# A change to a kernel

A Trainium2 kernel in raw Bass. Each change is traced through the code before it is run; then its result is given, and at the end why.

## The inputs

From the reference program:

~~~python
D_MODEL = 1024
BATCH = 1
SEQ = 512
DEPTH = 1
HEAD_DIM = 64
N_HEADS = 8
N_KV_HEADS = 2
GROUP = N_HEADS // N_KV_HEADS
WINDOW = 128
BLOCK = 128
ATTN_SCALE = HEAD_DIM ** -0.5
ATTN_WIDTH = N_HEADS * HEAD_DIM
KV_WIDTH = N_KV_HEADS * HEAD_DIM
CONV_GROUPS = 8
CONV_WIDTH = CONV_GROUPS * 64
CONV_K = 3
IN_WIDTH = ATTN_WIDTH + 2 * KV_WIDTH + 3 * CONV_WIDTH + 2 * D_MODEL
D_FF = 2816
FFN_CONV_K = 3
NORM_EPS = 1e-5
DEPTH_2 = 2
CHUNK = 64
MIX_WIDTH = D_MODEL
ATT_HEADS = 8
ATT_HEAD_DIM = 64
ATT_WIDTH = ATT_HEADS * ATT_HEAD_DIM
LEFT_CHUNKS = 8
BAND = (LEFT_CHUNKS + 1) * CHUNK
REL_CLIP = 256
RET_HEADS = 4
RET_HEAD_DIM = 128
RET_WIDTH = RET_HEADS * RET_HEAD_DIM
SPLIT_WIDTHS = (ATT_WIDTH, ATT_WIDTH, ATT_WIDTH, ATT_WIDTH,
                RET_WIDTH, RET_WIDTH, RET_WIDTH, RET_WIDTH)
IN_WIDTH_2 = sum(SPLIT_WIDTHS)
EPS = 1e-6
ROPE_BASE = 10000.0
NEG_INF = -1e30
_drawn_inputs = setup_inputs
def setup_inputs(seed=0):
    out = dict(first_inputs(seed))
    for name, value in second_inputs(seed + 1).items():
        if name != "x":
            out[name + "_2"] = value
    return out
def setup_inputs(seed=0):
    import zlib
    import numpy as np
    out = dict(_drawn_inputs(seed))
    spreads = {}
    factors = {'sinks': 7.599, 'ffn_norm': 2.922, 'rel_bias_2': 8.0, 'final_gain_2': 2.867}
    for name, (base, spread) in spreads.items():
        noise = np.random.default_rng([zlib.crc32(name.encode()), seed]).standard_normal(out[name].shape)
        drawn = base * np.exp(spread * noise) if base else spread * noise
        out[name] = __import__('jax').numpy.asarray(drawn.astype(out[name].dtype))
    for name, factor in factors.items():
        out[name] = (out[name] * factor).astype(out[name].dtype)
    return out
~~~

## The kernel

This version passes the check below. Parts that the changes do not touch are left out, as marked.

~~~python
from contextlib import ExitStack
import numpy as np
import concourse.bass as bass
from concourse import mybir
F32 = mybir.dt.float32
F32R = mybir.dt.float32r
I32 = mybir.dt.int32
ALU = mybir.AluOpType
ACT = mybir.ActivationFunctionType
P = 128
SEQ = 512
NB = SEQ // P
D = 1024
KT = D // P
D_FF = 2816
# ... lines 16 to 20 left out
RET_HEADS, RET_DIM = 4, 128
FF_PASSES = FT // 2
IN1, BRANCH, OUT1, UP, DOWN = 0, 34, 42, 50, 94
IN2, OUT2, LAYER_UNITS = 116, 148, 40
UNITS = IN2 + 2 * LAYER_UNITS
LAYERS = 2
# ... lines 27 to 31 left out
ROTATED_TILES = ("q0", "q1", "k0", "k1", "q2", "q3", "k2", "k3")
DOWN_ORDER = [0, 2, 1, 3, 4, 6, 5, 7]
# ... lines 34 to 43 stand in the diff
FIRST_UNITS = 4
def main_bank(u):
    if FIRST_UNITS <= u < FIRST_UNITS + 3:
        return u
    if ATT1 <= u < ATT1 + len(ROUNDS1) + 3:
        return (u - ATT1) % 3
    layer_unit = (u - IN2) % LAYER_UNITS
    if u >= IN2 and THREE_FIRST <= layer_unit < THREE_FIRST + THREE_UNITS:
# ... lines 52 to 58 left out
def shape_constants():
# ... lines 60 to 62 left out
    for h in range(RET_HEADS):
# ... lines 64 to 68 left out
        keys = np.exp((MIDDLE - P * np.arange(STATES)[None, :] - p) * log_g) * RET_DIM ** -0.5
# ... lines 70 to 74 left out
def two_pi_parts(scale):
    rest, parts = 2 * np.pi * scale, []
    for _ in range(5):
        unit = 2.0 ** (np.floor(np.log2(rest)) - 8)
# ... lines 79 to 86 left out
):
# ... lines 88 to 91 left out
    K = 1024
    placed = [base]
# ... lines 94 to 98 left out
    ident = keep("ident", [P, P], F32)
# ... lines 100 to 102 left out
    placed[0] = (placed[0] + 2 * K - 1) // (2 * K) * (2 * K)
# ... lines 104 to 106 left out
    h = keep("h", [P, KT, SEQ], F32)
    x_hi = keep("x_hi", [P, KT, SEQ], F32R)
# ... lines 109 to 119 stand in the diff
    gg = keep("gg", [P, KT], F32)
    sink_cols = keep("sink_cols", [P, 8], F32)
    consts = keep("consts", [P, N_CONSTS], F32)
    peak = keep("peak", [P, 2, 2, 2], F32)
    neg_peak = keep("neg_peak", [P, 2, 2, 2], F32)
    total = keep("total", [P, 2, 2, 2], F32)
    sink_exp = keep("sink_exp", [P, 2, 2, 2], F32)
    share = keep("share", [P, 2, 2, 2], F32)
# ... lines 128 to 131 left out
    def at(name, shape, dt, kb):
        size = int(np.prod(shape[1:])) * 4
        end = region + int(kb * K) + size
        assert end <= 229344, (name, end - 229344)
        return nc.alloc_sbuf_tensor_at(name, shape, dt, offset=region + int(kb * K))
# ... lines 137 to 151 left out
    q1 = at("q1", [P, 4, SEQ], F32, 64)
    k_twice = at("k_twice", [P, 2, SEQ], F32, 72)
# ... lines 154 to 162 stand in the diff
    g_hi = at("g_hi", [P, FT, SEQ], F32R, 0)
    g_lo = at("g_lo", [P, FT, SEQ], F32R, 44)
    up_in = at("up_in", [P, 2, SEQ + 2], F32, 88)
    gate_y = at("gate_y", [P, 2, SEQ], F32, 92.0625)
    val_y = squares
# ... lines 168 to 172 left out
    rv = at("rv", [P, NB, SEQ], F32, 44)
    rel = at("rel", [P, 8, SEQ], F32, 52)
# ... lines 175 to 183 stand in the diff
    decayed = at("decayed", [P, 2, SEQ], F32, 88)
    y_hi = at("y_hi", [P, KT, SEQ], F32R, 8)
# ... lines 186 to 188 left out
    turns_i = nc.alloc_sbuf_tensor_at("turns_i", [P, SEQ], I32, offset=squares_at)
    turns_f = nc.alloc_sbuf_tensor_at("turns_f", [P, SEQ], F32, offset=squares_at + 4 * SEQ)
    out_rows = at("out_rows", [P, NB, D], F32, 28)
    gain_row = at("gain_row", [P, D], F32, 76)
    main = [nc.alloc_psum_tensor(f"main{i}", [P, SEQ], F32) for i in range(4)]
# ... lines 194 to 212 stand in the diff
        return straight_pair[:, n % 2, :]
    def swapped(n):
        return swapped_pair[:, n % 2, :]
    def round_banks(n):
        return (aux[2], main[3]) if n % 2 else (aux[0], aux[1])
    def spans(steps, blocks):
        at, placed = 0, []
        for t, b in steps:
            width = P * len(blocks(b))
# ... lines 222 to 224 left out
    rounds1 = [spans(steps, lambda b: list(range(max(b - 1, 0), b + 1))) for steps in ROUNDS1]
    rounds2 = [spans(steps, lambda b: list(range(b + 1))) for steps in ROUNDS2]
# ... lines 227 to 231 left out
    def block_of(tile, b):
        return tile[:, b * P:(b + 1) * P]
# ... lines 234 to 237 left out
    def sem(name):
        return nc.alloc_semaphore(name)
# ... lines 240 to 282 left out
    peaked = sem("peaked")
# ... lines 284 to 291 stand in the diff
    attn_ready = sem("attn_ready")
# ... lines 293 to 341 left out
    class Steps:
# ... lines 343 to 345 left out
        def then(self, instruction):
            self.n += 1
            instruction.then_inc(self.semaphore, 1)
        def settle(self):
            self.engine.wait_ge(self.semaphore, self.counts.get(self.n, self.n))
# ... lines 351 to 363 left out
    ROWS = IN2 + LAYER_UNITS * (LAYERS - 1) + 32
# ... lines 365 to 370 stand in the diff
        if in_rows(u):
# ... lines 372 to 376 left out
    block_cm = nc.Block()
# ... lines 378 to 384 stand in the diff
        def load(slot, first, second):
            sp.dma_start(raw[:, slot, 0:4, :], first).then_inc(raw_loaded[slot], 16)
            sp.dma_start(raw[:, slot, 4:8, :], second).then_inc(raw_loaded[slot], 16)
        def projection(n, w, c0):
            panel(n, tile_rows(w, 0, 4, c0, 256), tile_rows(w, 4, 4, c0, 256))
        def x_chunk(c):
            sp.dma_start(x_rows[:, :, 256 * c:256 * c + 256],
                         x[0, :, 256 * c:256 * c + 256].rearrange("(b p) d -> p b d", p=P))\
                .then_inc(x_loaded[c], 16)
        def small_loads():
            rows = lambda v: v.rearrange("(t p) -> t p", p=P)
            sp.dma_start(vec_rows[C_BIN:C_FFN, :], rows(b_in[0])).then_inc(vec_loaded, 16)
            sp.dma_start(vec_rows[C_FFN:C_FIN, :], rows(ffn_norm[0])).then_inc(vec_loaded, 16)
            sp.dma_start(vec_rows[C_FIN:C_GAIN, :], rows(final_norm)).then_inc(vec_loaded, 16)
            sp.dma_start(vec_rows[C_GAIN:C_FGAIN, :],
                          norm_gain_2.rearrange("l (t p) -> (l t) p", p=P)).then_inc(vec_loaded, 16)
            sp.dma_start(vec_rows[C_FGAIN:C_CONV, :], rows(final_gain_2)).then_inc(vec_loaded, 16)
# ... lines 402 to 405 left out
            sp.dma_start(sink_cols[:], sinks.to_broadcast((P, 8))).then_inc(vec_loaded, 16)
            sp.dma_start(bias_rows[:], rel_bias_2.rearrange("l h r -> (l h) r")).then_inc(bias_loaded, 16)
# ... lines 408 to 422 left out
        for i in range(2, 17):
            projection(i, w_in[0], IN1_TILES[2 * i] * P)
            if i == 6:
                sp.wait_ge(band_ready, 1)
                sp.dma_start(band_rows, band[:]).then_inc(band_stored, 16)
# ... lines 428 to 432 left out
        with sp.Fori(0, FF_PASSES) as i:
            counts = snapped(sp, [4 * i + UP - 2, 4 * i + UP])
            columns = snapped(sp, [256 * i, 256 * i + D_FF])
            for part in range(2):
                halves = [w_up[0][512 * j:512 * j + 512, bass.ds(columns[part], 256)]
                          .rearrange("(k p) c -> p k c", p=P) for j in range(2)]
                sp.wait_ge(lo_ready, counts[part])
                load((UP // 2 + part) % 2, *halves)
        for i in range(11):
# ... lines 442 to 447 left out
            sp.wait_ge(lo_ready, 2 * n - 2)
            for j in range(2):
                dst = raw[:, n % 2, 4 * j:4 * j + 4, :].rearrange("p (k c) n -> p k (c n)", c=2)
# ... lines 451 to 456 stand in the diff
                             tile_rows(w, 2 * (pair + e), 2, column, 512)).then_inc(raw_loaded[n % 2], 16)
        for layer in range(LAYERS):
            n0 = (IN2 + LAYER_UNITS * layer) // 2
# ... lines 460 to 468 left out
        sp.wait_ge(rotated, 8 * LAYERS)
        sp.dma_start(gain_row[:], final_gain_2.rearrange("(a d) -> a d", a=1).to_broadcast((P, D)))\
            .then_inc(gain_loaded, 16)
        for b in range(NB):
            rows = slice(b * P, (b + 1) * P)
            sp.wait_ge(right_ready, b + 1)
            sp.dma_start(out[0, rows, 512:], out_rows[:, b, 512:]).then_inc(out_stored, 16)
            sp.wait_ge(left_ready, b + 1)
            sp.dma_start(out[0, rows, 0:512], out_rows[:, b, 0:512]).then_inc(out_stored, 16)
        sp.wait_ge(out_stored, 32 * NB)
    @block.tensor
    def _(pe):
        def products(u, bank, rows, right_hi, right_lo, first, last, waits=None):
# ... lines 482 to 522 left out
        def spread_factor(index):
            pe.wait_ge(diagonal_ready, index + 1)
            if index == 3:
                pe.wait_ge(factor_ready, 3)
            spread_diagonal().then_inc(factor_spread, 1)
        def turn_v():
            for b in range(NB):
# ... lines 530 to 557 stand in the diff
                key = keys(t)[:, blocks[0] * P:(blocks[-1] + 1) * P]
# ... lines 559 to 577 stand in the diff
                pe.transpose(main[3][:, 0:P], ident[:], ident[:])
        warm_up(3)
        pe.wait_ge(mix_loaded, 16)
        pe.transpose(aux[3][:, 0:KT], vec_rows[0:KT, :], ident[0:KT, 0:KT]).then_inc(vec_turned, 1)
# ... lines 582 to 612 left out
        for a in range(2):
            done = pe.transpose(aux[0][:, 128 + 66 * a:194 + 66 * a], tap_rows[:, a, :],
                                ident[0:66, 0:66])
# ... lines 616 to 618 left out
        def slot1(r):
            if r == 0:
# ... lines 621 to 635 stand in the diff
                turn_v()
        for u in range(BRANCH, OUT1):
            operands_wait(u)
            if u == BRANCH:
                pe.wait_ge(attn_ready, 4)
                pe.wait_ge(conv_ready, 4)
                pe.wait_ge(mixed_read, len(ROUNDS1))
# ... lines 643 to 683 left out
        for layer in range(LAYERS):
            u0 = IN2 + LAYER_UNITS * layer
            def slot2(r, layer=layer, u0=u0):
                if r == 0 and layer == LAYERS - 1:
                    pe.wait_ge(h_copied, KT)
                for t in range(4):
                    if t in [step[0] for m in rounds_scored(r, ROUNDS2) for step in ROUNDS2[m]]:
# ... lines 691 to 697 stand in the diff
                    pe.wait_ge(ret_decayed, n)
                for b in range(NB):
                    done = pe.matmul(block_of(aux[0], b), block_of(rk[:, head, :], b),
                                     block_of(rq[:, head, :], b), start=True, stop=True)
# ... lines 702 to 820 left out
        for v in range(6):
            pe.wait_ge(lo_ready, ROWS + v + 1)
            for k in (2 * (v % 4), 2 * (v % 4) + 1):
                if v < 4:
                    pe.wait_ge(y_ready, KT * (LAYERS - 1) + k + 1)
# ... lines 826 to 838 left out
    def _(act):
        steps = Steps(act, scalar_step)
# ... lines 841 to 846 left out
        def split(u, loaded=None, done=None):
# ... lines 848 to 853 left out
            act.activation(w_hi[:, u % 4, :, :], raw_unit(u), ACT.Copy).then_inc(hi_ready, 1)
        def input_tile(n, k, gain):
            act.activation(x_hi[:, k, :], h[:, k, :], ACT.Copy, scale=gain).then_inc(x_hi_ready, 1)
            square(n, k)
        def square(n, k, two=False):
# ... lines 859 to 861 left out
            if two:
                if n > 2 * KT + 1:
                    act.wait_ge(final_added, n - 2 * KT - 1)
                act.activation(gained[:, n % 2, :], h[:, k, :], ACT.Square,
                               scale=cols[:, C_FIN + k:C_FIN + k + 1])
            act.activation(squares[:, n % 2, :], h[:, k, :], ACT.Square)\
                .then_inc(sq_ready, 1)
        def norm_root(index, norms):
            act.wait_ge(norm_inverted, index + 1)
            act.activation(r_tok[:, 0:norms, :], r_tok[:, 0:norms, :], ACT.Sqrt).then_inc(root_ready, 1)
        def spread(index, target):
            act.wait_ge(factor_spread, index + 1)
            act.activation(target, aux[3][:], ACT.Copy).then_inc(factor_ready, 1)
        def exps(n, r, spans, soft, sinks=False):
            for half in range(2):
# ... lines 877 to 902 stand in the diff
            act.activation(w_hi[:, u, rows, :], raw[:, u // 2, rows, (u % 2) * P:(u % 2 + 1) * P],
                           ACT.Copy).then_inc(hi_ready if half else half_hi, 1)
        def round_x(k):
            act.wait_ge(x_turned, k + 1)
            act.activation(x_hi[:, k, :], aux[k % 4][:], ACT.Copy, scale=cols[:, C_MIX + k:C_MIX + k + 1])\
# ... lines 908 to 930 left out
        split(6)
# ... lines 932 to 945 stand in the diff
            bias = cols[:, C_BIN + tile:C_BIN + tile + 1]
            if u < 6:
                act.wait_ge(bank_empty, u + 1)
                row = q1[:, u, :] if u < 4 else k_raw[:] if u == 4 else v_raw[:]
                if u == 4:
                    steps.then(act.activation(row, row, ACT.Identity, bias=bias))
                    steps.settle()
# ... lines 953 to 957 left out
                else:
                    act.activation(row, row, ACT.Identity, bias=bias).then_inc(biased, 1)
            if u == 9:
                act.wait_ge(v_turned, 1)
                turned_v = aux[3][:].rearrange("p (b g d) -> p b g d", b=NB, g=2)
                act.activation(v_rows[:], turned_v, ACT.Copy).then_inc(v_ready, 1)
            if u in (10, 11, 16, 17):
                act.wait_ge(bank_empty, u + 1)
                act.activation(cx[:, u % 2, :], cx[:, u % 2, :], ACT.Identity, bias=bias)\
                    .then_inc(biased, 1)
            if u in (11, 12, 17, 18):
# ... lines 969 to 976 stand in the diff
                tile = 8 * g + m
                done = act.activation(gates[:, tile, :], gates[:, tile, :], ACT.Sigmoid,
                                      bias=cols[:, C_BIN + 18 + tile:C_BIN + 19 + tile])
            done.then_inc(gate_ready, 1)
        open_gates(0)
        for u in range(BRANCH, OUT1):
# ... lines 983 to 988 left out
            act.activation(merged_hi[:, m, :], gates[:, m, :], ACT.Copy).then_inc(merged_hi_ready, 1)
# ... lines 990 to 1000 left out
        def finish_value(part, k, count):
            act.wait_ge(g_made, count)
            act.activation(g_hi[:, bass.ds(k, 1), :].rearrange("p k s -> p (k s)"), val_y[:, part, :],
                           ACT.Copy).then_inc(g_hi_ready, 1)
        def feed_forward(i, first):
# ... lines 1006 to 1008 left out
            before, now, after = snapped(act, [2 * i - 1, 2 * i, 2 * i + 1])
# ... lines 1010 to 1013 left out
            for part in range(4):
# ... lines 1015 to 1020 left out
                if not first:
                    act.wait_ge(g_made if part < 2 else g_ready, (before, now)[part % 2])
                if part == 0:
                    steps.settle()
                act.activation((gate_y if part < 2 else val_y)[:, part % 2, :],
                               up_in[:, part % 2, 2:SEQ + 2], ACT.Copy,
                               scale=last_taps[:, 0, part // 2, part % 2:part % 2 + 1])\
# ... lines 1028 to 1042 left out
        for u in range(DOWN, IN2):
# ... lines 1044 to 1051 left out
            if panel in (5, 10):
                n0 = (0 if panel == 5 else 4) + 2 * c
                for n in (n0, n0 + 1):
                    k = DOWN_ORDER[n]
                    act.wait_ge(bank_empty, DOWN + n + 1)
                    act.activation(x_hi[:, k, :], h[:, k, :], ACT.Copy, scale=gg[:, k:k + 1])\
# ... lines 1058 to 1060 left out
                if u >= IN2 - 2:
                    split(u + 4)
# ... lines 1063 to 1069 stand in the diff
                if phase >= 1 and head < RET_HEADS:
                    act.wait_ge(ret_state_made, STATES * n + phase)
                    act.activation(block_of(states(head), phase - 1), aux[1][:, 0:P], ACT.Copy)\
                        .then_inc(ret_state_ready, 1)
                if phase == 0 and 1 <= head <= RET_HEADS:
                    act.wait_ge(ret_read, n)
                    for b in range(NB):
                        done = act.activation(block_of(decayed[:, (head - 1) % 2, :], b),
# ... lines 1078 to 1083 left out
                if phase == 0 and head >= 2:
                    act.wait_ge(ret_turned, n - 1)
                    act.activation(rq[:, head - 2, :], aux[3][:], ACT.Copy).then_inc(ret_normed, 1)
# ... lines 1087 to 1100 left out
            for i in range(32):
                u = u0 + i
                if i == 3:
                    act.wait_ge(root_ready, 3 + layer)
                    for b in range(NB):
# ... lines 1106 to 1109 left out
                        act.activation(v2[:, b, :], main[b][:], ACT.Copy,
                                       scale=r_tok[:, 1 - layer, b:b + 1]).then_inc(bank_empty, 1)
                slot(2 * i)
                if 17 <= i < 25:
                    n = 8 * layer + i - 17
# ... lines 1115 to 1120 stand in the diff
                slot(2 * i + 1)
                if layer == LAYERS - 1 and TURN_H <= i < TURN_H + KT:
                    k = i - TURN_H
                    act.wait_ge(h_turned, k + 1)
                    act.activation(h[:, k, :], aux[k % 2][:], ACT.Copy).then_inc(h_copied, 1)
# ... lines 1126 to 1147 left out
            act.activation(y_hi[:, 7, :], gate2[:, (u0 + 31) % 4, :], ACT.Copy).then_inc(y_hi_ready, 1)
# ... lines 1149 to 1167 left out
        for b in range(NB):
# ... lines 1169 to 1178 left out
            act.activation(out_rows[:, b, 0:512], out_rows[:, b, 0:512], ACT.Copy,
                           scale=r_tok[:, 0, b:b + 1]).then_inc(left_ready, 1)
    @block.vector
    def _(dve):
        steps = Steps(dve, vector_step)
# ... lines 1184 to 1192 left out
        def input_rest(n, k, gain):
            dve.wait_ge(x_hi_ready, n + 1)
            dve.scalar_tensor_tensor(x_lo[:, k, :], h[:, k, :], gain, x_hi[:, k, :].bitcast(F32),
                                     ALU.mult, ALU.subtract).then_inc(x_ready, 1)
        def invert_norm(index, eps, two=False):
            dve.wait_ge(norm_summed, index + 1)
# ... lines 1199 to 1205 left out
            dve.reciprocal(r_tok[:, norms, :], r_tok[:, norms, :]).then_inc(norm_inverted, 1)
        def make_diagonal(which, ready=diagonal_ready):
# ... lines 1208 to 1211 left out
            for b in range(NB):
                done = dve.scalar_tensor_tensor(diag_lo[:, b, :], ident[:], r_tok[:, which, b:b + 1],
                                                diag_hi[:, b, :].bitcast(F32), ALU.mult, ALU.subtract)
            done.then_inc(ready, 1)
        def apply_factor(u, target, scale=None):
            if scale is None:
                dve.tensor_tensor(target, all_banks[main_bank(u)][:], factor[:], ALU.mult).then_inc(bank_empty, 1)
            else:
                dve.scalar_tensor_tensor(target, all_banks[main_bank(u)][:], scale, factor[:], ALU.mult, ALU.mult)\
                    .then_inc(bank_empty, 1)
# ... lines 1222 to 1229 stand in the diff
                        start(t, half), ALU.add, ALU.max, peak[:, n % 2, half, step:step + 1])
                done.then_inc(peaked, 1)
            for half in range(2):
                dve.wait_ge(peaked, 2 * n + half + 1)
                steps_of = slice(0, len(spans))
                dve.tensor_scalar(neg_peak[:, n % 2, half, steps_of], peak[:, n % 2, half, steps_of],
                                  -1.0, None, ALU.mult).then_inc(peak_ready, 1)
        def read_mixed(n, target):
            dve.wait_ge(mixed, n - n % 2 + 2)
# ... lines 1239 to 1258 stand in the diff
            dve.wait_ge(hi_ready if half else half_hi, u + 1)
            rows = slice(4 * half, 4 * half + 4)
# ... lines 1261 to 1299 left out
        dve.tensor_copy(band[:, 0:383], bias_rows[:, 129:512])
        dve.tensor_copy(band[:, 383:BAND], bias_rows[:, 512:513].to_broadcast((16, 256)))
# ... lines 1302 to 1311 stand in the diff
            dve.wait_ge(attn_hi_ready, t + 1)
            dve.tensor_tensor(attn_lo[:, t, :], q1[:, t, :], attn_hi[:, t, :].bitcast(F32),
                              ALU.subtract).then_inc(attn_ready, 1)
        def convolve(t, slot):
# ... lines 1316 to 1327 left out
            for j in (1, 0):
                steps.settle()
                steps.then(dve.scalar_tensor_tensor(conv_f[:], conv_in[:, j:SEQ + j], tap(j), conv_f[:],
                                                    ALU.mult, ALU.add))
            steps.settle()
            dve.scalar_tensor_tensor(conv_f[:], cb[:, slot, :], bias_b, conv_f[:], ALU.add, ALU.mult)\
# ... lines 1334 to 1336 left out
            dve.tensor_tensor(conv_lo[:, t, :], conv_f[:], conv_hi[:, t, :].bitcast(F32),
# ... lines 1338 to 1345 stand in the diff
            target = targets[u] if u < 12 else targets[u - 6] if u < 18 else gates[:, u - 18, :]
# ... lines 1347 to 1349 left out
            if u in (11, 12, 17, 18):
# ... lines 1351 to 1358 stand in the diff
            dve.tensor_tensor(merged_lo[:, m, :], gates[:, m, :], merged_hi[:, m, :].bitcast(F32),
                              ALU.subtract).then_inc(merged_ready, 1)
        for u in range(BRANCH, OUT1):
# ... lines 1362 to 1364 left out
            steps.then(dve.tensor_tensor(gates[:, m, :], main[u % 4][:], gates[:, m, :], ALU.mult))
# ... lines 1366 to 1375 left out
        def add_residual(u, k, bank):
            dve.tensor_tensor(h[:, k, :], bank, h[:, k, :], ALU.add).then_inc(bank_empty, 1)
# ... lines 1378 to 1389 left out
        def convolve_ff(part, bank, tile, pair):
# ... lines 1391 to 1397 left out
            dve.scalar_tensor_tensor(target, up_in[:, part % 2, 0:SEQ], tap(0), target,
                                     ALU.mult, ALU.add).then_inc(up_made, 1)
            if part >= 2:
                dve.wait_ge(up_made, tile)
                dve.wait_ge(silu_ready, pair)
                dve.tensor_tensor(target, target, gate_y[:, part % 2, :], ALU.mult).then_inc(g_made, 1)
# ... lines 1404 to 1409 left out
        def feed_forward(i, first):
            units = snapped(dve, [4 * i + UP + j for j in range(9)])
            tiles = snapped(dve, [4 * i + j for j in range(-1, 4)])
            two_before, before, now, after = snapped(dve, [2 * i + j for j in range(-2, 2)])
# ... lines 1414 to 1454 left out
        def rotary_step(step):
# ... lines 1456 to 1463 left out
            else:
# ... lines 1465 to 1474 left out
                dve.tensor_scalar(cos_t[:], turns_f[:], -1.0, float(np.float32(np.pi / 2)),
                                  ALU.mult, ALU.add).then_inc(angle_ready, 1)
# ... lines 1477 to 1509 left out
        for layer in range(LAYERS):
            u0 = IN2 + LAYER_UNITS * layer
            def slot2(r, layer=layer):
                first = len(ROUNDS1) + len(ROUNDS2) * layer
# ... lines 1514 to 1520 stand in the diff
                           lambda t, half: NO_MAX, soft2)
                for m in rounds_mixed(r, rounds2):
                    read_mixed(first + m, mixed_tile(q2, ROUNDS2[m]))
            def ret_slot(r, layer=layer):
# ... lines 1525 to 1529 left out
                if phase == 0 and head < RET_HEADS:
# ... lines 1531 to 1537 left out
                    dve.tensor_tensor(split_blocks(key_rows(head)), split_blocks(aux[1][:, P:]),
                                      fall.rearrange("p (b o) -> p b o", o=1).to_broadcast((P, STATES, P)),
                                      ALU.mult).then_inc(ret_k_ready, 1)
                    dve.tensor_tensor(rq[:, head, P:], rq[:, head, P:], decay[:, head, P:], ALU.mult)\
                        .then_inc(ret_q_ready, 1)
                if phase == 1 and head >= 1:
# ... lines 1544 to 1547 left out
                    dve.reciprocal(r_tok[:, 0, :], r_tok[:, 0, :]).then_inc(ret_inverted, 1)
# ... lines 1549 to 1577 left out
            for i in range(32):
# ... lines 1579 to 1583 left out
                if i == 7:
                    for b in range(NB):
# ... lines 1586 to 1589 left out
                        dve.tensor_scalar(rv[:, b, :], main[b][:], r_tok[:, 1 - layer, b:b + 1], None,
                                          ALU.mult).then_inc(bank_empty, 1)
# ... lines 1592 to 1663 left out
        for b in range(NB):
# ... lines 1665 to 1670 left out
            dve.reciprocal(r_tok[:, 0, b:b + 1], r_tok[:, 0, b:b + 1]).then_inc(row_inverted, 1)
            dve.wait_ge(row_root, b + 1)
            dve.scalar_tensor_tensor(wide(out_rows[:, b, 512:]), h_rows(1, b), r_tok[:, 0, b:b + 1],
                                     wide(gain_row[:, 512:]), ALU.mult, ALU.mult).then_inc(right_ready, 1)
    @block.gpsimd
    def _(pool):
        steps = Steps(pool, pool_step)
# ... lines 1678 to 1684 left out
        steps.then(pool.affine_select(out=window[:], in_=window[:], compare_op=ALU.is_gt, fill=MASKED,
                                      base=0, pattern=[[1, 256]], channel_multiplier=-1))
        steps.settle()
        steps.then(pool.affine_select(out=window[:], in_=window[:], compare_op=ALU.is_ge, fill=MASKED,
                                      base=P, pattern=[[-1, 256]], channel_multiplier=1))
# ... lines 1690 to 1709 left out
        for layer in range(LAYERS):
            pool.wait_ge(rel_loaded, 16 * (layer + 1))
            pool.memset(rel[0:64, :, 0:64], MASKED).then_inc(masked, 1)
            for n in range(8 * layer, 8 * layer + 8):
# ... lines 1714 to 1716 left out
                steps.then(pool.tensor_tensor(swapped(n), swapped(n), sin_t[:], ALU.mult))
                steps.settle()
# ... lines 1719 to 1725 stand in the diff
                gather((3 + layer) * KT, 3 + layer)
    block_cm.__exit__(None, None, None)
_INS = ["x", "mix_norm", "w_in", "b_in", "sinks", "conv_w", "w_attn_branch", "w_conv_branch", "w_out",
# ... lines 1729 to 1749 left out
~~~

## The check

Each version is built for the chip and then run in the instruction-level simulator with its race detector on. The run must end, and the outputs must be finite and agree with the reference within bounds. A version can fail by a data race, a semaphore race, a deadlock, NaN or inf, wrong values, a read of memory that it has not written, or a refusal by the build. The simulator fills memory that was never written with NaN and refuses most reads of bytes that still belong to an earlier tile.

## Change 1, to the kernel above

~~~diff
--- before.py
+++ after.py
@@ -34,10 +34,11 @@
 ROUNDS1 = [[(t, 2 * j), (t, 2 * j + 1)] for t in range(4) for j in range(2)]
 ROUNDS2 = [steps for t in (0, 2) for steps in
            ([(t, 0), (t, 2)], [(t, 3)], [(t + 1, 0), (t + 1, 2)], [(t, 1), (t + 1, 1)], [(t + 1, 3)])]
-ATT2_SLOTS = [92 + 6 * r + (8 if r >= 4 else 0) for r in range(len(ROUNDS2) + 3)]
+ATT1_SLOTS = [156 + 18 * (r // 2) + 10 * (r % 2) for r in range(len(ROUNDS1) + 3)]
+ATT2_SLOTS = [92 + 13 * (r // 2) + 8 * (r % 2) + (6 if r >= 4 else 0) for r in range(len(ROUNDS2) + 3)]
 STATES = NB - 1
 MIDDLE = SEQ // 2
-ATT1 = 20
+ATT1 = 19
 C_MIX, C_BIN, C_FFN, C_FIN, C_GAIN, C_FGAIN, C_CONV = 0, 8, 42, 50, 58, 74, 82
 N_COLS = 94
 THREE_FIRST, THREE_UNITS = 8, 15
@@ -109,11 +110,14 @@
     x_lo = keep("x_lo", [P, KT, SEQ], F32R)
     factor = keep("factor", [P, SEQ], F32)
     diag_hi = keep("diag_hi", [P, NB, P], F32R)
+    placed[0] = (placed[0] + K - 1) // K * K
     sum_sq_at = placed[0]
     sum_sq = keep("sum_sq", [P, 2, SEQ], F32)
     diag_lo = nc.alloc_sbuf_tensor_at("diag_lo", [P, NB, P], F32R, offset=sum_sq_at + 4 * SEQ)
     squares_at = placed[0]
     squares = keep("squares", [P, 2, SEQ], F32)
+    assert squares_at == sum_sq_at + 4 * K
+    both_sums = nc.alloc_sbuf_tensor_at("both_sums", [P, 2, 2 * SEQ], F32, offset=sum_sq_at)
     taps = keep("taps", [P, 132], F32)
     last_taps = keep("last_taps", [P, 1, 2, 2], F32)
     early_taps = keep("early_taps", [P, 2, 2, 2], F32)
@@ -154,9 +158,9 @@
     v_rows = at("v_rows", [P, NB, 2, 64], F32, 76)
     k_raw = at("k_raw", [P, SEQ], F32, 80)
     v_raw = at("v_raw", [P, SEQ], F32, 82)
-    soft1_half = at("soft1_half", [P, 2, SEQ], F32, 88)
-    soft1_even = [at("soft1_even0", [P, 2, SEQ], F32, 36), at("soft1_even1", [P, 2, SEQ], F32, 44)]
-    turned1_pair = at("turned1_pair", [P, 2, 2, SEQ], F32, 80)
+    soft1_pair = [at("soft1_pair0", [P, 2, SEQ], F32, 36), at("soft1_pair1", [P, 2, SEQ], F32, 44)]
+    late_gates = at("late_gates", [P, 2, 2 * SEQ], F32, 24)
+    blocks_turned = at("blocks_turned", [P, 2, 4, SEQ // 2], F32, 80)
     window = at("window", [P, 256], F32, 94)
     merged_hi = at("merged_hi", [P, KT, SEQ], F32R, 64)
     merged_lo = at("merged_lo", [P, KT, SEQ], F32R, 80)
@@ -175,9 +179,9 @@
     decay = at("decay", [P, RET_HEADS, SEQ], F32, 68)
     cos_t = at("cos_t", [P, SEQ], F32, 92)
     sin_t = at("sin_t", [P, SEQ], F32, 94)
-    soft2_odd = [at("soft2_odd0", [P, 2, SEQ], F32, 32), at("soft2_odd1", [P, 2, SEQ], F32, 40)]
-    soft2_pair = at("soft2_pair", [P, 2, 2, SEQ], F32, 80)
-    turned2_half = at("turned2_half", [P, 2, SEQ], F32, 88)
+    soft2_pair = [at("soft2_pair0", [P, 2, SEQ], F32, 32), at("soft2_pair1", [P, 2, SEQ], F32, 40)]
+    rel_begin = at("rel_begin", [P, 2, 2 * SEQ], F32, 52)
+    swapped_on = at("swapped_on", [P, 4, 2 * SEQ], F32, 76)
     straight_pair = at("straight_pair", [P, 2, SEQ], F32, 16)
     swapped_pair = at("swapped_pair", [P, 2, SEQ], F32, 76)
     gate2 = at("gate2", [P, 4, SEQ], F32, 80)
@@ -194,19 +198,19 @@
     aux = [nc.alloc_psum_tensor(f"aux{i}", [P, SEQ], F32) for i in range(4)]
     all_banks = main + aux
     def soft1(r, half):
-        return (soft1_even + [soft1_half, squares])[r % 4][:, half, :]
+        return soft1_pair[r % 2][:, half, :]
     def soft2(r, half):
-        return soft2_odd[r % 2][:, half, :] if r % 4 >= 2 else soft2_pair[:, r % 2, half, :]
-    def turned1(r):
-        return turned1_pair[:, r % 2, :, :]
-    def turned2(r):
-        return squares if r % 2 else turned2_half
+        return soft2_pair[r % 2][:, half, :]
+    def turned1(n):
+        return late_gates[:] if n % 2 else both_sums[:]
+    def turned2(n):
+        return (both_sums[:], swapped_on[:, 0:4:3, :], both_sums[:], rel_begin[:], both_sums[:])[n]
     def mixed_columns(n, step):
         return slice((2 * (n % 2) + step) * P, (2 * (n % 2) + step + 1) * P)
     def rounds_scored(r, rounds):
         return (r, r + 1) if r % 2 == 0 and r < len(rounds) else ()
     def rounds_turned(r, rounds):
-        return (r - 3, r - 2) if r % 2 and 3 <= r < len(rounds) + 3 else ()
+        return (r - 2, r - 1) if r % 2 == 0 and 2 <= r < len(rounds) + 2 else ()
     def rounds_mixed(r, rounds):
         return (r - 4, r - 3) if r % 2 == 0 and 4 <= r < len(rounds) + 3 else ()
     def straight(n):
@@ -284,8 +288,11 @@
     peak_ready = sem("peak_ready")
     exp_ready = sem("exp_ready")
     probs_ready = sem("probs_ready")
+    sinks_less = sem("sinks_less")
+    sinks_exp = sem("sinks_exp")
+    shares_ready = sem("shares_ready")
     probs_turned = sem("probs_turned")
-    turned_ready = sem("turned_ready")
+    turned_ready = [sem(f"turned_ready{i}") for i in range(2)]
     mixed = sem("mixed")
     mixed_read = sem("mixed_read")
     attn_hi_ready = sem("attn_hi_ready")
@@ -365,6 +372,8 @@
     TURN_H = 3
     def h_rows(half, b):
         return h[:, 4 * half:4 * half + 4, b * P:(b + 1) * P]
+    def turned_count(n):
+        return 256 * (n // 4 + 1)
     def in_rows(u):
         return u >= ROWS or u >= IN2 and (u - IN2) % LAYER_UNITS < VALUE_UNITS
     def raw_unit(u):
@@ -378,7 +387,25 @@
     block = block_cm.__enter__()
     @block.sync
     def _(sp):
+        moves = [(ATT1_SLOTS[r + 2] / 8, r, turned1(r // 2)) for r in range(0, len(ROUNDS1), 2)]
+        for layer in range(LAYERS):
+            moves += [(IN2 + LAYER_UNITS * layer + ATT2_SLOTS[r + 2] / 8,
+                       len(ROUNDS1) + len(ROUNDS2) * layer + r, turned2(r // 2)) for r in range(0, len(ROUNDS2), 2)]
+        def move_blocks(n, turned):
+            sp.wait_ge(probs_turned, 2 * n + 4)
+            if n >= 4:
+                sp.wait_ge(mixed, n - 2)
+            for a in range(4):
+                for b in range(4):
+                    sp.dma_start(turned[32 * b:32 * b + 32, :, 256 * a:256 * a + 256],
+                                 blocks_turned[32 * a:32 * a + 32, :, b, :])\
+                        .then_inc(turned_ready[n // 2 % 2], 16)
+        def moves_before(n):
+            while moves and moves[0][0] < 2 * n - 6:
+                unit, r, turned = moves.pop(0)
+                move_blocks(r, turned)
         def panel(n, first, second):
+            moves_before(n)
             if n >= 2:
                 sp.wait_ge(lo_ready, 2 * n - 2)
             load(n % 2, first, second)
@@ -451,6 +478,7 @@
                 src = pair[j].rearrange("p k c n -> p k (c n)")
                 sp.dma_start(dst, src).then_inc(raw_loaded[n % 2], 16)
         def rows_panel(n, w, pair, column):
+            moves_before(n)
             sp.wait_ge(lo_ready, 2 * n - 2)
             for e in range(2):
                 sp.dma_start(raw[:, n % 2, 4 * e:4 * e + 4, :].rearrange("p (k r) c -> p k (r c)", k=2),
@@ -530,28 +558,19 @@
                 done = pe.transpose(aux[3][:, b * P:(b + 1) * P], v_raw[:, b * P:(b + 1) * P], ident[:])
             done.then_inc(v_turned, 1)
         def mix(n, spans, value, turned):
-            pe.wait_ge(turned_ready, n + 1)
+            groups = turned[:, n % 2, :].rearrange("p (a s) -> p a s", a=4)
+            pe.wait_ge(turned_ready[n // 2 % 2], turned_count(n))
             if n >= 2:
                 pe.wait_ge(mixed_read, n - n % 2)
             for step, (t, b, blocks, columns) in enumerate(spans):
                 for j, kb in enumerate(blocks):
                     for half in range(2):
                         rows = slice(64 * half, 64 * half + 64)
-                        column = columns.start + j * P
+                        at = P * half + columns.start // 4 + 32 * j
                         done = pe.matmul(aux[3][rows, mixed_columns(n, step)], value(t, kb, half),
-                                         turned[:, half, column:column + P],
+                                         groups[:, :, at:at + 32],
                                          start=j == 0, stop=j == len(blocks) - 1)
             done.then_inc(mixed, 1)
-        def turn(n, r, spans, soft, scored_behind):
-            if n >= 1:
-                pe.wait_ge(turned_ready, n - n % 2)
-            for half in range(2):
-                pe.wait_ge(probs_ready, 2 * n + half + 1)
-                if scored_behind:
-                    pe.wait_ge(peaked, 2 * (n + 2) + half + 1)
-                for j in range(spans[-1][3].stop // P):
-                    done = pe.transpose(block_of(round_banks(n)[half], j), block_of(soft(r, half), j), ident[:])
-                done.then_inc(probs_turned, 1)
         def score(n, spans, queries, keys):
             for t, b, blocks, columns in spans:
                 query = queries[:, t, b * P:(b + 1) * P]
@@ -559,19 +578,15 @@
                 for half in range(2):
                     if n >= 2 and columns.start == 0:
                         pe.wait_ge(peaked, 2 * (n - 2) + half + 1)
-                        if n >= 4:
-                            pe.wait_ge(turned_ready, n - 3)
                     rows = slice(64 * half, 64 * half + 64)
                     done = pe.matmul(round_banks(n)[half][:, columns], query[rows], key[rows], start=True, stop=True)
                     if columns == spans[-1][3]:
                         done.then_inc(scored, 1)
-        def attention_slot(r, first, rounds, queries, keys, value, soft, turned):
-            for m in rounds_turned(r, rounds):
-                turn(first + m, m, rounds[m], soft, m + 2 < len(rounds))
+        def attention_slot(r, first, rounds, queries, keys, value, turned):
             for m in rounds_scored(r, rounds):
                 score(first + m, rounds[m], queries, keys)
             for m in rounds_mixed(r, rounds):
-                mix(first + m, rounds[m], value, turned(m))
+                mix(first + m, rounds[m], value, turned(m // 2))
         pe.wait_ge(ident_ready, 1)
         def warm_up(times):
             for _ in range(times):
@@ -621,15 +636,15 @@
                 pe.wait_ge(v_ready, 1)
                 pe.wait_ge(bank_empty, emptied(ATT1 - 1))
             attention_slot(r, 0, rounds1, q1, lambda t: k_twice[:, t // 2, :],
-                           lambda t, kb, half: v_rows[:, kb, t // 2, :], soft1, turned1)
+                           lambda t, kb, half: v_rows[:, kb, t // 2, :], turned1)
         sum_norm(KT)
         pe.wait_ge(cols_ready, 2)
         for u in range(IN1 + FIRST_UNITS, BRANCH):
             def between(k, u=u):
                 if k == 4 and u == 5:
                     spread_factor(0)
-                if k == 4 and ATT1 <= u < ATT1 + len(ROUNDS1) + 3:
-                    slot1(u - ATT1)
+                if 8 * u + k in ATT1_SLOTS:
+                    slot1(ATT1_SLOTS.index(8 * u + k))
             project(u, 0, between)
             if u == 8:
                 pe.wait_ge(biased, 6)
@@ -691,7 +706,7 @@
                         pe.wait_ge(bank_empty, emptied(u0 + KEY_UNITS[t]))
                 attention_slot(r, len(ROUNDS1) + len(ROUNDS2) * layer, rounds2, q2, lambda t: k2[:, t, :],
                                lambda t, kb, half: v2[:, kb, t * P + 64 * half:t * P + 64 * half + 64],
-                               soft2, turned2)
+                               turned2)
             def ret_score(head, n):
                 pe.wait_ge(rotated, 8 * layer + ROTATED_TILES.index(f"k{head}") + 1)
                 if n:
@@ -877,26 +892,26 @@
                 act.wait_ge(peak_ready, 2 * n + half + 1)
                 for step, (t, b, blocks, columns) in enumerate(spans):
                     which = (slice(None), n % 2, half, slice(step, step + 1))
-                    if sinks:
-                        act.activation(sink_exp[which], sink_cols[:, 2 * t + half:2 * t + half + 1],
-                                       ACT.Exp, bias=neg_peak[which])
                     block = soft(r, half)[:, columns]
                     done = act.activation(block, block, ACT.Exp, bias=neg_peak[which],
                                           accum_out=total[which])
                 done.then_inc(exp_ready, 1)
-        def copy_turned(n, spans, turned):
-            if n >= 2:
-                act.wait_ge(mixed, n - 1)
-            width = spans[-1][3].stop
+            if sinks:
+                act.wait_ge(sinks_less, n + 1)
+                which = (slice(None), n % 2, slice(None), slice(0, len(spans)))
+                act.activation(sink_exp[which], sink_exp[which], ACT.Exp).then_inc(sinks_exp, 1)
+        def normalise(n, r, spans, soft):
+            act.wait_ge(shares_ready, n + 1)
             for half in range(2):
-                act.wait_ge(probs_turned, 2 * n + half + 1)
-                done = act.activation(turned[:, half, 0:width], round_banks(n)[half][:, 0:width], ACT.Copy)
-            done.then_inc(turned_ready, 1)
-        def attention_slot(r, first, rounds, soft, turned, sinks):
-            for m in rounds_turned(r, rounds):
-                copy_turned(first + m, rounds[m], turned(m))
+                for step, (t, b, blocks, columns) in enumerate(spans):
+                    block = soft(r, half)[:, columns]
+                    done = act.activation(block, block, ACT.Copy, scale=share[:, n % 2, half, step:step + 1])
+                done.then_inc(probs_ready, 1)
+        def attention_slot(r, first, rounds, soft, sinks):
             for m in rounds_scored(r, rounds):
                 exps(first + m, m, rounds[m], soft, sinks)
+            for m in rounds_scored(r - 1, rounds):
+                normalise(first + m, m, rounds[m], soft)
         def split_half(u, half):
             act.wait_ge(raw_loaded[u // 2] if half else half_loaded[u // 2], 16)
             rows = slice(4 * half, 4 * half + 4)
@@ -932,14 +947,15 @@
         split(7)
         spread(0, factor[:])
         def slot1(r):
-            attention_slot(r, 0, rounds1, soft1, turned1, True)
+            attention_slot(r, 0, rounds1, soft1, True)
         def attn_round(t):
             act.wait_ge(mixed_read, 2 * t + 2)
             act.activation(attn_hi[:, t, :], q1[:, t, :], ACT.Copy).then_inc(attn_hi_ready, 1)
         for u in range(IN1, BRANCH):
             tile = IN1_TILES[u]
-            if ATT1 <= u < ATT1 + len(ROUNDS1) + 3:
-                slot1(u - ATT1)
+            for r, steps_before in enumerate(ATT1_SLOTS):
+                if 8 * u < steps_before <= 8 * u + 8:
+                    slot1(r)
             act.wait_ge(unit_done, u + 1)
             if u >= FIRST_UNITS:
                 split(u + 4)
@@ -969,8 +985,9 @@
                 t = (11, 12, 17, 18).index(u)
                 act.wait_ge(conv_made, t + 1)
                 act.activation(conv_hi[:, t, :], conv_f[:], ACT.Copy).then_inc(conv_hi_ready, 1)
-            if u - ATT1 in (4, 6, 8, 10):
-                attn_round((u - ATT1 - 4) // 2)
+            for t in range(4):
+                if 8 * u < ATT1_SLOTS[2 * t + 4] <= 8 * u + 8:
+                    attn_round(t)
         def open_gates(m):
             act.wait_ge(bank_empty, 18 + 8 + m + 1)
             for g in range(2):
@@ -1063,7 +1080,7 @@
         for layer in range(LAYERS):
             u0 = IN2 + LAYER_UNITS * layer
             def slot2(r, layer=layer):
-                attention_slot(r, len(ROUNDS1) + len(ROUNDS2) * layer, rounds2, soft2, turned2, False)
+                attention_slot(r, len(ROUNDS1) + len(ROUNDS2) * layer, rounds2, soft2, False)
             def ret_slot(r, layer=layer):
                 head, phase = divmod(r, 4)
                 n = 4 * layer + head
@@ -1115,6 +1132,8 @@
                     act.wait_ge(bank_empty, emptied(u - 1))
                     if n >= 2:
                         act.wait_ge(rotated, n - 1)
+                    if i == 17:
+                        act.wait_ge(mixed, len(ROUNDS1) + len(ROUNDS2) * layer + 4)
                     act.activation(swapped(n)[0:64, :], straight(n)[64:128, :], ACT.Copy)
                     act.activation(swapped(n)[64:128, :], straight(n)[0:64, :], ACT.Copy)\
                         .then_inc(swap_ready, 1)
@@ -1222,8 +1241,8 @@
         def soften(n, r, spans, table, scale, start, soft):
             for half in range(2):
                 dve.wait_ge(scored, 2 * n + half + 1)
-                if n >= 4:
-                    dve.wait_ge(probs_turned, 2 * (n - 4) + half + 1)
+                if n >= 2:
+                    dve.wait_ge(probs_turned, 2 * (n - 2) + half + 1)
                 for step, (t, b, blocks, columns) in enumerate(spans):
                     done = dve.tensor_tensor_reduce(
                         soft(r, half)[:, columns], round_banks(n)[half][:, columns], table(t, b, half), scale,
@@ -1239,20 +1258,37 @@
             columns = slice(mixed_columns(n, 0).start, mixed_columns(n, target.shape[1] - 1).stop)
             mixed_rows = aux[3][:, columns].rearrange("p (e s) -> p e s", s=P)
             dve.tensor_copy(target, mixed_rows).then_inc(mixed_read, 1)
-        def normalise(n, r, spans, soft, with_sink):
+        def subtract_from_sinks(n, spans):
+            t, steps_of = spans[0][0], len(spans)
+            for half in range(2):
+                dve.wait_ge(peak_ready, 2 * n + half + 1)
+            sinks_of = sink_cols[:, 2 * t:2 * t + 2].rearrange("p (h o) -> p h o", o=1)
+            dve.tensor_tensor(sink_exp[:, n % 2, :, 0:steps_of], neg_peak[:, n % 2, :, 0:steps_of],
+                              sinks_of.to_broadcast((P, 2, steps_of)), ALU.add).then_inc(sinks_less, 1)
+        def find_shares(n, spans, with_sink):
             for half in range(2):
                 dve.wait_ge(exp_ready, 2 * n + half + 1)
             which = (slice(None), n % 2, slice(None), slice(0, len(spans)))
             if with_sink:
+                dve.wait_ge(sinks_exp, n + 1)
                 steps.then(dve.tensor_tensor(total[which], total[which], sink_exp[which], ALU.add))
                 steps.settle()
-            steps.then(dve.reciprocal(share[which], total[which]))
-            steps.settle()
+            dve.reciprocal(share[which], total[which]).then_inc(shares_ready, 1)
+        def turn(n, r, spans, soft):
+            if n >= 2:
+                before = n - n % 2 - 2
+                dve.wait_ge(turned_ready[before // 2 % 2], turned_count(before))
+            width = spans[-1][3].stop
+            if n == 0:
+                steps.then(dve.memset(blocks_turned[:, 0, :, :].rearrange("p b (h c) -> p b h c", h=2)
+                                      [:, :, :, width // 4:], 0.0))
+                steps.settle()
             for half in range(2):
-                for step, (t, b, blocks, columns) in enumerate(spans):
-                    block = soft(r, half)[:, columns]
-                    done = dve.tensor_scalar(block, block, share[:, n % 2, half, step:step + 1], None, ALU.mult)
-                done.then_inc(probs_ready, 1)
+                dve.wait_ge(probs_ready, 2 * n + half + 1)
+                places = blocks_turned[:, r % 2, :, P * half:P * half + width // 4]
+                dve.transpose(places.rearrange("p b (k i) -> p k b i", i=32),
+                              soft(r, half)[:, 0:width].rearrange("p (k b j) -> p k b j", b=4, j=32))\
+                    .then_inc(probs_turned, 1)
         dve.wait_ge(vec_turned, 1)
         dve.tensor_copy(cols[:, C_MIX:C_MIX + KT], aux[3][:, 0:KT]).then_inc(cols_ready, 1)
         def split_half(u, half):
@@ -1302,10 +1338,13 @@
         dve.memset(band[:, BAND:BAND + 1], 0.0).then_inc(band_ready, 1)
         def slot1(r):
             for m in rounds_scored(r - 1, rounds1):
-                normalise(m, m, rounds1[m], soft1, True)
+                find_shares(m, rounds1[m], True)
+            for m in rounds_turned(r, rounds1):
+                turn(m, m, rounds1[m], soft1)
             for m in rounds_scored(r, rounds1):
                 soften(m, m, rounds1[m], lambda t, b, half: window[:, 0 if b else P:256], 0.125,
                        lambda t, half: sink_cols[:, 2 * t + half:2 * t + half + 1], soft1)
+                subtract_from_sinks(m, rounds1[m])
             for m in rounds_mixed(r, rounds1):
                 read_mixed(m, mixed_tile(q1, ROUNDS1[m]))
         def attn_rest(t):
@@ -1338,8 +1377,9 @@
                               ALU.subtract).then_inc(conv_ready, 1)
         dve.wait_ge(factor_ready, 1)
         for u in range(IN1, BRANCH):
-            if ATT1 <= u < ATT1 + len(ROUNDS1) + 3:
-                slot1(u - ATT1)
+            for r, steps_before in enumerate(ATT1_SLOTS):
+                if 8 * u < steps_before <= 8 * u + 8:
+                    slot1(r)
             dve.wait_ge(unit_done, u + 1)
             targets = [q1[:, 0, :], q1[:, 1, :], q1[:, 2, :], q1[:, 3, :], k_raw[:], v_raw[:],
                        cb[:, 0, :], cb[:, 1, :], cc[:, 0, :], cc[:, 1, :], cx[:, 0, :], cx[:, 1, :]]
@@ -1351,8 +1391,9 @@
                 t = (11, 12, 17, 18).index(u)
                 dve.wait_ge(bank_empty, u)
                 convolve(t, t % 2)
-            if u - ATT1 in (4, 6, 8, 10):
-                attn_rest((u - ATT1 - 4) // 2)
+            for t in range(4):
+                if 8 * u < ATT1_SLOTS[2 * t + 4] <= 8 * u + 8:
+                    attn_rest(t)
         def merged_rest(m):
             dve.wait_ge(merge_made, m + 1)
             dve.wait_ge(merged_hi_ready, m + 1)
@@ -1514,7 +1555,9 @@
                 if r == 0:
                     dve.wait_ge(masked, layer + 1)
                 for m in rounds_scored(r - 1, rounds2):
-                    normalise(first + m, m, rounds2[m], soft2, False)
+                    find_shares(first + m, rounds2[m], False)
+                for m in rounds_turned(r, rounds2):
+                    turn(first + m, m, rounds2[m], soft2)
                 for m in rounds_scored(r, rounds2):
                     soften(first + m, m, rounds2[m],
                            lambda t, b, half: rel[:, 2 * t + half, (b + 1) * P - 1::-1], 1.0,
@@ -1719,7 +1762,7 @@
                 pool.wait_ge(straight_ready, n + 1)
                 kind, head = ROTATED_TILES[n % 8]
                 if n % 8 == 4:
-                    pool.wait_ge(probs_turned, 2 * (len(ROUNDS1) + len(ROUNDS2) * layer + 8))
+                    pool.wait_ge(probs_turned, 2 * (len(ROUNDS1) + len(ROUNDS2) * (layer + 1)))
                 target = (rq if kind == "q" else rk)[:, int(head), :]
                 pool.tensor_tensor(target, straight(n), swapped(n), ALU.add).then_inc(rotated, 1)
             if layer < LAYERS - 1:
~~~

### Trace

1. The hunks in order.
 - Constants: `ATT1_SLOTS` is new, `ATT2_SLOTS` is respaced, `ATT1` goes from 20 to 19.
 - Kept buffers: 1 KiB rounding, and `both_sums` laid over `sum_sq`, `diag_lo` and `squares`.
 - Region buffers: `soft1_pair`, `late_gates`, `blocks_turned`, `soft2_pair`, `rel_begin`, `swapped_on`.
 - Helpers: `turned1`, `turned2`, and `rounds_turned` moved to even slots.
 - Semaphores: `sinks_less`, `sinks_exp`, `shares_ready`, two `turned_ready`, and `turned_count`.
 - SP: `move_blocks` and `moves_before`.
 - PE: `turn` removed; `mix` reads `groups`; one wait dropped from `score`.
 - ACT: one sink exponential per round, `normalise` taken over, `copy_turned` removed, and a `mixed` wait at i == 17.
 - DVE: `subtract_from_sinks`, `find_shares`, `turn`.
 - Pool: a larger `probs_turned` count.

2. Slots. `ATT1_SLOTS` is 156, 166, 174, 184, 192, 202, 210, 220, 228, 238, 246. PE meets 156 at u=19 k=4, 192 at u=23 k=8 and 246 at u=30 k=6. ACT and DVE use `8 * u < steps_before <= 8 * u + 8`, so 192 falls in u=23, ahead of the wait for unit 23's result. Could that block PE? Unit 24 uses bank (24-19)%3=2, last held by unit 21, which DVE has already emptied. No cycle there.

3. Layout of the new transpose. Each 32x32 block is turned in place, as the Trainium skill's VectorE page says of the DVE transpose. Thus `blocks_turned[32a+j, r, b, 128*half+32k+i]` = `soft[32a+i, 128k+32b+j]`. The DMA sends rows 32a.. of column b to `turned[32b+j, r, 256a+...]`. `mix` takes `at = P * half + columns.start // 4 + 32 * j`; block k starts at 128k, so 128k/4 = 32k. Over a=0..3 and 32 columns this gives queries 32a+i against keys 32b+j: the correct transpose, 128 moving columns.

4. Unwritten bytes? Round 0 spans 1+2 blocks, 384 columns, so each half fills 96 of 128 columns. The DMA moves all 256. The `n == 0` memset zeros `width // 4:`, 96 to 128, in both halves and settles. Rounds 1, 3, ... are 512 wide, and all ROUNDS2 rounds are 512. Later 384-wide rounds retain finite, unused bytes.

5. Count of `turned_ready`. A move is 16 DMAs of 16, which is 256. Pair p uses semaphore p%2, and `256 * (n // 4 + 1)` gives 256, 256, 512, 512 for pairs 0 to 3. Can pair p+2 raise the semaphore before pair p's wait passes? `sp.wait_ge(mixed, n - 2)` for pair p+2 requires every round of pair p to be mixed, so PE has passed. DVE waited on pair p in `turn` of pair p+1, ahead of the `probs_turned` needed by p+2. Every wait is for the full total, as the skill's DMA page requires.

6. Reuse of `turned`. Pairs 0 and 2 share `both_sums`, separated by that `mixed` wait. Pair 8 (layer 0's last) and pair 9 (layer 1's first) are adjacent and both in `both_sums`; n=18 waits only for `mixed` 16. The order comes from DVE: `read_mixed` for rounds 16 and 17 waits for `mixed` 18 before layer 1's `turn` can raise `probs_turned` to 40.

7. Reuse of `blocks_turned` (80 to 88 KiB). `turn` waits for the previous pair's full DMA count. `k_raw` and `v_raw` were consumed at units 4 to 8. `gate2` covers the same bytes later. The last pair's DMA is waited for by PE's mix at step 176, and DVE's `read_mixed` follows it at i=21. The exact gate writes are left out.

8. Region overlaps. `late_gates` is at 24 to 32 KiB; its name suggests gate tiles 12 to 15, written from u=30. DVE's slot 10, at u=30, waits for all mixes before that evacuation. `rel_begin` covers `rel` tiles 0 to 3 (t=0,1), read by rounds 0 to 4; it is filled only after DVE turns rounds 6 and 7. `swapped_on[:, 0:4:3]` is 76–80 and 88–92, clear of `blocks_turned`. `swapped_pair` at 76 is rewritten at i=17, closed by `act.wait_ge(mixed, ... + 4)`. `decayed` at 88 comes with the retention slots, whose steps are left out.

9. Soft buffers. Round n reuses n-2's, and `soften` waits for `probs_turned` 2(n-2)+half+1, raised by `turn` itself; each even slot calls `turn` before `soften`. Heads 2 and 3 of the rotation now wait for all ten rounds' `probs_turned`, since `soft2_pair` is used through rounds 8 and 9. The last turn is at i=20 and tile 4 at i=21, so the wait is met.

10. Waits that left with PE's `turn`. Score banks are now read only by DVE's `soften`; `peaked` of n-2 closes their rewrite. After the last scores, does retention take `aux[0]` safely? Mix at slot 12 waits for a move that follows DVE's softening. Retention's place relative to step 176 is in left-out lines.

11. Sinks. `subtract_from_sinks` waits for both halves' `peak_ready`, and t is the same for both steps of a ROUNDS1 round. ACT waits for `sinks_less`; `find_shares` waits for `sinks_exp`. Rewriting `sink_exp` at n+2 follows `find_shares(n)` one slot earlier. `normalise` waits for `shares_ready`, raised once per round in all 28 rounds, and raises `probs_ready` twice. `share[n%2]` is rewritten only after `turn(n)` has waited for that.

12. Does SP block? Pair 0's move is due before panel 14 (22 > 21.75), pair 1's before 16, pair 2's before 17, pair 3's before 18. Panel 15, ahead of pair 1's move, waits for lo_ready 28, i.e. unit 27, split around iteration 23; the turn needing pair 1 runs at u=26. In layer 0 the first move precedes panel 68 (130 > 129.1), and its mix at unit 131.5 needs no unit from 136 on. Layer 1's last precedes panel 92, well inside 97. The calls for panels 17 and up are left out.

13. `both_sums` also covers `diag_lo` and `sum_sq`. PE reads them for the factor in earlier units, before it scores; turning and moving follow those scores. The rotary use of `squares` is left out; the removed odd `turned2` wrote the same bytes at i=13 too.

14. Space: rounding adds under 1 KiB, and the total cannot be formed from the printed lines. `sum_sq` is 4096 bytes, so the assert on `squares_at` holds provided `keep` adds no padding.

15. Weighing. No printed line yields a certain fault. The riskiest new access is the SBUF-to-SBUF move into buffers shared with other data, closed by `sp.wait_ge(mixed, n - 2)`, `turned_count` and the i == 17 wait. What remains is exposure to unseen retention and rotary placement and to the space limit. The forecast is that the version passes.

Verdict before the run: it passes the check (chance of passing: 73 in 100).

### Result

The version passed the check.

## Why change 1 passed

A near version read memory that it had not written, or went out of bounds:

~~~text
RuntimeError: Attempt to read data for sbuf tensor blocks_turned_102 (id: 59) accessed memory that's potentially conflicting with
  - k_raw_97 (line 140, 
~~~

From that version to this one:

~~~diff
--- before.py
+++ after.py
@@ -1280,4 +1280,8 @@
                 dve.wait_ge(turned_ready[before // 2 % 2], turned_count(before))
             width = spans[-1][3].stop
+            if n == 0:
+                steps.then(dve.memset(blocks_turned[:, 0, :, :].rearrange("p b (h c) -> p b h c", h=2)
+                                      [:, :, :, width // 4:], 0.0))
+                steps.settle()
             for half in range(2):
                 dve.wait_ge(probs_ready, 2 * n + half + 1)
~~~

The weak point is the first round's narrow tile. `ROUNDS1[0]` covers one block and two blocks, so `width` is 384, and `dve.transpose` fills 96 of the 128 columns of each half in `blocks_turned[:, 0]`. `move_blocks` nevertheless sends `blocks_turned[32 * a:32 * a + 32, :, b, :]`, all 256 columns. Slot 0 of `blocks_turned` lies at 80 to 84 KiB of the region, over `k_raw` (80 to 82) and `v_raw` (82 to 84).

The near version lacks the `n == 0` memset. Its message reports a read of `blocks_turned` that conflicts with `k_raw`: columns 96 to 127 of each half still held the earlier tensor's bytes. The reader is not named in the printed part; it is likely the DMA. The rule is the check's own: it "refuses most reads of bytes that still belong to an earlier tile".

The memset writes `width // 4:` of both halves, and `steps.settle()` precedes the transposes. Round 1 is 512 wide and fills slot 1. Later 384-wide rounds also use slot 0, whose tails then belong to `blocks_turned`.

No product uses the tails: for round 0 `mix` ends at column 96 of each half. Stale tails would therefore be moved but not used; a chip run without the memset is not run.

The trace in hindsight. The forecast was right. Step 4 decided it: it found 384 columns, 96 of 128 filled per half, a DMA of all 256, and the memset from 96 to 128. Recounted, these hold, as do the slot numbers, the counts 256, 256, 512, 512, the move panels 14, 16, 17, 18, 68 and 92, and the byte ranges. 

Step 15 named the moves into shared buffers as the riskiest access, while the near run broke at their source, which step 4 had closed. Steps 7, 8, 10, 12, 13 and 14 left gate writes, the place of `gates`, retention, later panel calls, rotary use and the space total to unprinted lines. The pass settles those doubts for the simulator and the build only.

To carry over. When a full-width move replaces a copy of only the used width, compare what the first, narrowest round writes with what the move reads, and find the line that writes the rest, above all where the buffer lies over an earlier tensor.
